# A change to a kernel

A Trainium2 kernel in raw Bass. Each change is traced through the code before it is run; then its result is given, and at the end why.

## The inputs

From the reference program:

~~~python
D_MODEL = 1024
BATCH = 1
SEQ = 512
DEPTH = 2
HEAD_DIM = 64
N_HEADS_A = 8
N_HEADS_B = 8
N_KV_HEADS_B = 2
DILATED_BRANCHES = ((128, 1), (512, 4), (2048, 16))
WINDOW_B = 128
REL_BUCKETS = 32
REL_MAX_DIST = 1024
N_REL_HEADS = N_HEADS_A + N_HEADS_B
D_ATTN_IN = (3 * N_HEADS_A + N_HEADS_B + 2 * N_KV_HEADS_B) * HEAD_DIM
D_ATTN_OUT = (N_HEADS_A + N_HEADS_B) * HEAD_DIM
RWKV_HEAD = 64
RWKV_HEADS = D_MODEL // RWKV_HEAD
DECAY_LORA = 64
AAA_LORA = 64
GATE_LORA = 128
D_FF = 4 * D_MODEL
N_ATTN_LAYERS = (DEPTH + 1) // 2
N_RWKV_LAYERS = DEPTH // 2
NORM_EPS = 1e-6
GN_EPS = 64e-5
NEG_INF = -1e30
F32 = jnp.float32
DEPTH_2 = 1
PLE_DIM = 256
S5_WIDTH = 512
S5_GROUP = 16
S5_GROUPS = S5_WIDTH // S5_GROUP
S5_STATE = 64
S5_DT_MIN = 1e-3
S5_DT_MAX = 1e-1
LRU_WIDTH = 1280
LRU_HEADS = 10
LRU_HEAD_DIM = LRU_WIDTH // LRU_HEADS
LRU_C = 8.0
CONV_WIDTH = 4
IN_COLS = 2 * S5_WIDTH + 2 * LRU_WIDTH + 2 * D_MODEL
_drawn_inputs = setup_inputs
def setup_inputs(seed=0):
    out = dict(first_inputs(seed))
    for name, value in second_inputs(seed + 1).items():
        if name != "x":
            out[name + "_2"] = value
    return out
def setup_inputs(seed=0):
    import zlib
    import numpy as np
    out = dict(_drawn_inputs(seed))
    spreads = {}
    factors = {'attn_sink': 8.0,
     'rk_gn_b': 4.613,
     'rk_w1': 5.709,
     'rk_w2': 6.013,
     's5_a_re_2': 64.0,
     's5_a_im_2': 37.576,
     's5_log_dt_2': 45.056,
     's5_b_re_2': 52.864,
     's5_b_im_2': 54.632,
     's5_c_re_2': 52.768,
     's5_c_im_2': 51.952,
     'conv_b_2': 5.697,
     'lru_b_a_2': 44.761,
     'lru_b_x_2': 8.0,
     'g_post_2': 2.849}
    for name, (base, spread) in spreads.items():
        noise = np.random.default_rng([zlib.crc32(name.encode()), seed]).standard_normal(out[name].shape)
        drawn = base * np.exp(spread * noise) if base else spread * noise
        out[name] = __import__('jax').numpy.asarray(drawn.astype(out[name].dtype))
    for name, factor in factors.items():
        out[name] = (out[name] * factor).astype(out[name].dtype)
    return out
~~~

## The kernel

This version passes the check below. Parts that the changes do not touch are left out, as marked.

~~~python
from contextlib import ExitStack
import numpy as np
import concourse.bass as bass
from concourse import mybir
P = 128
SEQ = 512
D = 1024
DT = D // P
FF = 4 * D
FT = FF // P
HEAD = 64
NORM_EPS = 1e-6
GN_EPS = 64e-5
NEG = -1e30
ARENA = 30800
UPB = 8
RING = 4
AHEAD = 2
BLOCK = UPB * P
CH = 64
# ... lines 21 to 24 left out
XT = S5W // P
LRUW = 1280
LT = LRUW // P
# ... lines 28 to 36 left out
PAD = SEQ + 2
# ... lines 38 to 43 left out
DENSE = [
    ("qk", 13, DT), ("v", 5, DT), ("attn_out", DT, DT),
    ("up0a", FT // 2, DT), ("down0a", DT, FT // 2), ("up0b", FT // 2, DT), ("down0b", DT, FT // 2),
    ("lora_w", 1, DT), ("lora_a", 1, DT), ("lora_g", 2, DT),
    ("r", DT, DT), ("k", DT, DT), ("rv", DT, DT), ("o", DT, DT),
    ("up1a", FT // 2, DT), ("down1a", DT, FT // 2), ("up1b", FT // 2, DT), ("down1b", DT, FT // 2),
# ... lines 50 to 56 stand in the diff
    for name, n, k in DENSE:
        first_block[name], first_tile[name] = len(last_tile), tile
        units = n * k
        for b in range(-(-units // UPB)):
            last = min(units, (b + 1) * UPB) - 1
            last_tile.append(tile + last // k + 1)
            split += name in SPLIT
# ... lines 64 to 66 left out
FIRST_BLOCK, FIRST_TILE, LAST_TILE, SPLIT_COUNT = plan()
# ... lines 68 to 87 left out
def constants():
# ... lines 89 to 101 left out
    def level(rows_first, l):
        w = 1 << l
        same = (row // (2 * w)) == (col // (2 * w))
        low, high = (row, col) if rows_first else (col, row)
# ... lines 106 to 128 left out
def program(nc, t, out, stop=None):
    ctx = ExitStack()
    with ctx:
        def sb(name, width):
            return ctx.enter_context(nc.sbuf_tensor(name, [P, width], F32))
        sems = {}
        def sem(name):
            if name not in sems:
                sems[name] = ctx.enter_context(nc.semaphore(name))
            return sems[name]
        def rounded(name, buf, width, first=0):
            return nc.alloc_sbuf_tensor_at(name, [P, width], F32R, offset=nc.lookup_mloc(buf).addr + 4 * first)
        ring = sb("ring", RING * BLOCK)
        ring_lo = rounded("ring_lo", ring, RING * BLOCK)
        ring_hi = ctx.enter_context(nc.sbuf_tensor("ring_hi", [P, RING * BLOCK], F32R))
        h = sb("h", DT * SEQ)
        u = sb("u", DT * PAD)
        u_lo = rounded("u_lo", u, DT * PAD)
# ... lines 147 to 153 left out
        arena = sb("arena", ARENA)
        ps = ctx.enter_context(nc.psum_tensor("ps", [P, 8 * SEQ], F32))
        lines_dram = nc.dram_tensor("bias_lines", [16, 2 * SEQ], F32)
        top = [0]
# ... lines 158 to 162 left out
        def take_rounded(name, width):
            take(width)
            return rounded(name, arena, width, top[0] - width)
        def take_parts(name, width):
            value, low = take(width), rounded(name + "_lo", arena, width, top[0] - width)
            return value, low, take_rounded(name + "_hi", width)
        def bank(b, width=SEQ):
            return ps[:, b * SEQ:b * SEQ + width]
        def tile(buf, i):
            return buf[:, bass.ts(i, SEQ)]
        def u_tile(i, shift=0):
            return u[:, bass.ds(i * PAD + 1 + shift, SEQ)]
        def u_lo_tile(i):
            return u_lo[:, bass.ds(i * PAD + 1, SEQ)]
# ... lines 177 to 180 left out
        def square_tile(n, x):
            return u_tile(x) if n % 2 else sq[:, x % 2 * SEQ:(x % 2 + 1) * SEQ]
# ... lines 183 to 189 left out
        def derived(at, n=1):
            return der[:, at:at + n]
        wbuf = take(DT * SEQ)
        stage0 = top[0]
# ... lines 194 to 196 left out
        attnT = take(DT * SEQ)
# ... lines 198 to 202 left out
        pt_sb = [take(SEQ) for _ in range(2)]
        o_tok = [take(P) for _ in range(2)]
# ... lines 205 to 216 stand in the diff
        kk = take(DT * SEQ)
        kTr = take(DT * SEQ)
# ... lines 219 to 222 left out
        pair0 = top[0]
        mixb = [take(DT * SEQ) for _ in range(2)]
        top[0] = pair0
        spare = [u[:, n * SEQ:(n + 1) * SEQ] for n in range(DT)]
        spare += [take(SEQ) for _ in range((ARENA - top[0]) // SEQ - 2)]
        names = ["al", "ro", "ka", "be", "kd", "g", "L", "Ma", "Mb", "Mr", "T", "TT", "X", "LM"]
        R = [dict(zip(names, spare[len(names) * d:])) for d in range(2)]
        vt, v_st = sq[:, 0:SEQ], sq[:, SEQ:2 * SEQ]
        st_w = [take(CH) for _ in range(2)]
        st_u = [take(CH) for _ in range(2)]
        st_s = [[take(CH) for _ in range(2)] for _ in range(2)]
# ... lines 234 to 239 stand in the diff
        gs = take(DT * SEQ)
        gl = take(DT * SEQ)
        lrux = take(LT * LPAD)
        free0 = [take(SEQ) for _ in range((ARENA - top[0]) // SEQ)]
        sgt = free0[0:2]
        s5b = u[:, 0:2 * ST * P]
        free1 = [tile(wbuf, n) for n in range(DT)] + free0
        V = [dict(zip(["A", "B", "S", "C", "v1", "v2", "v3", "v4"], free1[8 * n:])) for n in range(2)]
        conv = [u[:, n * SEQ:(n + 1) * SEQ] for n in range(DT)] + [tile(s5x, n) for n in range(2)]
        rate = [tile(wbuf, n) for n in range(DT)] + [tile(s5x, n) for n in range(2, 4)]
        i_t, root, fa, fb = free0[0:2], free0[2:4], free0[4:6], free0[6:8]
        pT = s5g[:, 0:2 * SEQ]
        def tmp(n):
            return arena[:, tmp0 + n * ST:tmp0 + (n + 1) * ST]
        y_ready, y_taken = sem("y_ready"), sem("y_taken")
        landed = [sem(f"weights_landed_{s}") for s in range(RING)]
        block = ctx.enter_context(nc.Block())
        @block.sync
        def _(sp):
            def stream(first, end):
                b = first
                while b < end:
                    step, m = None, 1
                    while b >= RING and b + RING * (m + 1) <= end:
                        now = [LAST_TILE[b + RING * m + j - RING] for j in range(RING)]
                        was = [LAST_TILE[b + RING * (m - 1) + j - RING] for j in range(RING)]
# ... lines 266 to 269 left out
                    if m >= 2:
                        with sp.Fori(0, m) as i:
                            for j in range(RING):
                                sp.wait_ge(y_ready, i * step + LAST_TILE[b + j - RING])
                                slot = (b + j) % RING
                                sp.dma_start(ring[:, slot * BLOCK:(slot + 1) * BLOCK],
                                             t["wall"][bass.ds(i * RING + b + j, 1)].rearrange("a p n -> (a p) n")
                                             ).then_inc(landed[slot], 16)
                        b += RING * m
                    else:
                        if b >= RING:
                            sp.wait_ge(y_ready, LAST_TILE[b - RING])
                        slot = b % RING
                        sp.dma_start(ring[:, slot * BLOCK:(slot + 1) * BLOCK], t["wall"][b]).then_inc(landed[slot], 16)
# ... lines 284 to 322 left out
        def _(pe):
            def dense(name, rhs, steps=1, rhs_ready=None, first=0, count=None):
                n, k = SHAPE[name]
                per = n // steps
                b0, t0 = FIRST_BLOCK[name], FIRST_TILE[name]
                def step(i):
                    for j in range(per):
                        if t0 + j >= 2:
                            pe.wait_ge(y_taken, i * per + (t0 + j - 1))
                        for x in range(k):
                            unit = j * k + x
                            b = b0 + unit // UPB
                            if unit % UPB == 0 or x == 0:
                                if name in SPLIT:
                                    pe.wait_ge(sem("weights_split"), i * (per * k // UPB) + SPLIT_COUNT[b])
                                else:
                                    rounds = per * k // UPB // RING if steps > 1 else 0
                                    pe.wait_ge(landed[b % RING], i * (16 * rounds) + 16 * (b // RING + 1))
                            if rhs_ready is not None:
                                rhs_ready(j, x)
                            at = (b % RING) * BLOCK + unit % UPB * P
                            if name in SPLIT:
                                high, low = rhs(x)
                                y, w_hi, w_lo = bank((t0 + j) % 2), ring_hi[:, at:at + P], ring_lo[:, at:at + P]
                                nc.tensor.matmul(y, w_hi, high, start=x == 0, stop=False)
                                nc.tensor.matmul(y, w_hi, low, start=False, stop=False)
                                mm = nc.tensor.matmul(y, w_lo, high, start=False, stop=x == k - 1)
                                continue
                            mm = nc.tensor.matmul(bank((t0 + j) % 2), ring[:, at:at + P], rhs(x),
                                                  start=x == 0, stop=x == k - 1)
                        mm.then_inc(y_ready, 1)
                if steps == 1:
                    step(0)
                else:
                    assert per % 2 == 0 and per * k % (UPB * RING) == 0
                    with pe.Fori(0, steps) as i:
                        step(i)
            def mean_square(n):
                for x in range(DT):
                    pe.wait_ge(sem("sq_ready"), DT * n + x + 1)
                    if x == 0 and n:
# ... lines 364 to 371 stand in the diff
                mm = nc.tensor.matmul(bank(5 + half)[0:16, :], rel_sb, onehot[:, half * SEQ:(half + 1) * SEQ],
                                      start=True, stop=True)
# ... lines 374 to 392 stand in the diff
                def place(n):
# ... lines 394 to 413 left out
                def values(n):
# ... lines 415 to 418 left out
                    for x in range(4):
                        at = x * 640 + e * HEAD
                        v = vtok[:, bass.ds(i * P + at, HEAD)] if half == 0 else vtok[:, at + 512:at + 512 + HEAD]
                        mm = nc.tensor.matmul(bank(6 + n % 2, HEAD),
                                              pt_sb[n % 2][:, x * P:(x + 1) * P], v, start=x == 0, stop=x == 3)
                    mm.then_inc(sem("o_ready"), 1)
                def turn_out(m):
                    pe.wait_ge(sem("o_taken"), i * 16 + (2 * m + 2))
                    if m >= 2:
                        pe.wait_ge(sem("ot_taken"), i * 8 + m)
                    nc.tensor.transpose(bank(m % 2, P), o_tok[m % 2], const("ident")
                                        ).then_inc(sem("ot_ready"), 1)
                pe.wait_ge(sem("ot_taken"), i * 8 + 1)
# ... lines 432 to 440 left out
                        turn_out((n - 3) // 2)
# ... lines 442 to 456 stand in the diff
            mlp(0, 2)
# ... lines 458 to 460 left out
            for m, (name, waits) in enumerate([("lora_w", 1), ("lora_a", 1), ("lora_g", 1), ("r", 1), ("k", 1), ("rv", 1)]):
                dense(name, lambda x: tile(mixb[m % 2], x),
# ... lines 463 to 472 left out
            def each(out, lhsT, rhs):
                pe.nop(nofuse=True)
                for c in range(NCH):
                    for e in range(2):
                        rows, at = slice(e * HEAD, (e + 1) * HEAD), slice(c * CH, (c + 1) * CH)
                        mm = nc.tensor.matmul(out[rows, at], lhsT[rows, at], rhs[rows, at], start=True, stop=True)
                return mm
            def each_turned(out, a):
                pe.nop(nofuse=True)
                for c in range(NCH):
                    for e in range(2):
                        rows, at = slice(e * HEAD, (e + 1) * HEAD), slice(c * CH, (c + 1) * CH)
                        mm = nc.tensor.matmul(out[rows, at], a[rows, at], const("eye", 0, CH)[rows, :],
                                              start=True, stop=True)
                return mm
            with pe.Fori(0, DT) as i:
# ... lines 489 to 493 left out
                A, B, C, O = [[bank(4 * d + x) for d in range(2)] for x in range(4)]
# ... lines 495 to 520 left out
                for l in range(1, LEVELS):
# ... lines 522 to 527 left out
                    for d in range(2):
                        n = 2 * (l - 1) + d
                        pe.wait_ge(sem("x_taken"), i * 10 + (n + 1))
                        mm = each(B[d], R[d]["TT"], R[d]["X"])
                        if l < LEVELS - 1:
                            mm = each(C[d], R[d]["X"], R[d]["TT"])
                        mm.then_inc(sem("dt_ready"), 1)
                for j in range(NCH):
                    for d in range(2):
                        n = 2 * j + d
                        c = j if d == 0 else NCH - 1 - j
                        at = slice(c * CH, (c + 1) * CH)
# ... lines 540 to 544 left out
                        for e in range(2):
                            rows = slice(e * HEAD, (e + 1) * HEAD)
                            mm = nc.tensor.matmul(A[d][rows, 0:CH], R[d]["Ma"][rows, at], vt[rows, at],
                                                  start=True, stop=j == 0)
                            if j:
                                mm = nc.tensor.matmul(A[d][rows, 0:CH], R[d]["al"][rows, at], st_s[d][j % 2][rows, :],
                                                      start=False, stop=True)
                        mm.then_inc(sem("w_ready"), 1)
                    for d in range(2):
                        n = 2 * j + d
                        c = j if d == 0 else NCH - 1 - j
                        at = slice(c * CH, (c + 1) * CH)
                        pe.wait_ge(sem("w_taken"), i * 16 + (n + 1))
                        pe.nop(nofuse=True)
                        for e in range(2):
                            rows = slice(e * HEAD, (e + 1) * HEAD)
                            mm = nc.tensor.matmul(B[d][rows, 0:CH], R[d]["T"][rows, at], st_w[d][rows, :],
                                                  start=True, stop=True)
                        mm.then_inc(sem("u_ready"), 1)
                    for d in range(2):
                        n = 2 * j + d
                        c = j if d == 0 else NCH - 1 - j
                        at = slice(c * CH, (c + 1) * CH)
                        pe.wait_ge(sem("u_taken"), i * 16 + (n + 1))
                        pe.nop(nofuse=True)
                        if j < NCH - 1:
                            for e in range(2):
# ... lines 572 to 574 left out
                                mm = nc.tensor.matmul(C[d][rows, 0:CH], R[d]["ka"][rows, at], vt[rows, at],
                                                      start=False, stop=True)
                            mm.then_inc(sem("s_ready_rw"), 1)
                        for e in range(2):
                            rows = slice(e * HEAD, (e + 1) * HEAD)
                            nc.tensor.matmul(O[d][rows, at], st_u[d][rows, :], R[d]["Mb"][rows, at],
                                             start=True, stop=False)
                            mm = nc.tensor.matmul(O[d][rows, at], vt[rows, at], R[d]["Mr"][rows, at],
                                                  start=False, stop=j == 0)
                            if j:
                                mm = nc.tensor.matmul(O[d][rows, at], st_s[d][j % 2][rows, :], R[d]["ro"][rows, at],
                                                      start=False, stop=True)
                        mm.then_inc(sem("o_ready_rw"), 1)
# ... lines 588 to 599 left out
            dense("o", lambda x: tile(rT, x))
            mean_square(5)
            if stop == "rwkv":
                return
            mlp(1, 6)
# ... lines 605 to 614 stand in the diff
                pe.wait_ge(sem("s5_turned"), 2 * (j + 1))
                m, rows = j // 4, slice(j % 4 * 32, j % 4 * 32 + 32)
# ... lines 617 to 631 left out
            dense("glu", lambda x: tile(s5x, x),
                  rhs_ready=lambda j, x: pe.wait_ge(sem("gelu_ready"), x + 1) if j == 0 else None)
            dense("w_bs", lambda x: tile(s5g, x),
                  rhs_ready=lambda j, x: pe.wait_ge(sem("s5_gated"), x + 1) if j == 0 else None)
            t0, b0 = FIRST_TILE["lru"], FIRST_BLOCK["lru"]
            for n in range(2 * LT):
                pe.wait_ge(y_taken, t0 + n - 1)
                if n % UPB == 0:
                    b = b0 + n // UPB
                    pe.wait_ge(landed[b % RING], 16 * (b // RING + 1))
                at = ((b0 + n // UPB) % RING) * BLOCK + n % UPB * P
                pe.wait_ge(sem("conv_ready"), n // 2 + 1)
                nc.tensor.matmul(bank((t0 + n) % 2), ring[:, at:at + P], conv[n // 2], start=True, stop=True
                                 ).then_inc(y_ready, 1)
            dense("w_bl", lambda x: tile(lrug, x),
                  rhs_ready=lambda j, x: pe.wait_ge(sem("lru_gated"), x + 1) if j == 0 else None)
            dense("w_out", lambda x: tile(gs, x),
# ... lines 649 to 651 left out
            dense("ple", lambda x: pT[:, x * SEQ:(x + 1) * SEQ])
            dense("gate", lambda x: tile(h, x),
                  rhs_ready=lambda j, x: pe.wait_ge(sem("h_ready"), 4 * DT + x + 1) if j == 0 else None)
        @block.scalar
        def _(act):
# ... lines 657 to 659 left out
                nc.scalar.activation(square_tile(n, x), src, ACT.Square).then_inc(sem("sq_ready"), 1)
            def split_high(b, i=0, step=0):
# ... lines 662 to 667 stand in the diff
                    act.wait_ge(sem("normed"), DT * n)
                nc.scalar.activation(rstd[:, :], bank(7), ACT.Sqrt, bias=const("eps", 0, 1)).then_inc(sem("rms_ready"), 1)
            def pre_norm(n):
                for x in range(DT):
                    if n == 0:
                        act.wait_ge(sem("x_loaded"), 16)
                    else:
# ... lines 675 to 682 stand in the diff
                root_mean(n)
            def take_tile(name, x, dst, func=ACT.Copy, **kw):
                act.wait_ge(y_ready, FIRST_TILE[name] + x + 1)
                nc.scalar.activation(dst, bank((FIRST_TILE[name] + x) % 2), func, **kw).then_inc(y_taken, 1)
# ... lines 687 to 695 left out
            act.wait_ge(sem("lam_abs"), 1)
            nc.scalar.activation(tmp(10)[:, 0:LT], tmp(9)[:, 0:LT], ACT.Exp, scale=-1.0).then_inc(sem("lam_exp"), 1)
# ... lines 698 to 708 stand in the diff
                    head = (2 * i + n % 2) if n < 8 else (i + 8 + 4 * (n % 2))
                    act.wait_ge(sem("max_ready"), i * 16 + (n + 1))
# ... lines 711 to 717 left out
                def output(n):
# ... lines 719 to 723 left out
                    nc.scalar.activation(o_tok[m % 2][:, n % 2 * HEAD:(n % 2 + 1) * HEAD],
                                         bank(6 + n % 2, HEAD), ACT.Copy,
                                         scale=small[:, 16 + r:17 + r]).then_inc(sem("o_taken"), 1)
                def turned(m):
                    act.wait_ge(sem("ot_ready"), i * 8 + (m + 1))
                    at = m % 4 * P + (4 * SEQ if m >= 4 else 0)
                    nc.scalar.activation(attnT[:, bass.ds(i * SEQ + at, P)], bank(m % 2, P)[:, ::-1],
                                         ACT.Copy).then_inc(sem("ot_taken"), 1)
# ... lines 732 to 736 left out
                        turned((n - 5) // 2)
                output(14)
# ... lines 739 to 745 stand in the diff
                act.wait_ge(sem("out_stored"), 16)
            if stop == "attn":
                finish()
                return
            def mlp(n, first_norm):
# ... lines 751 to 759 stand in the diff
                        for j in range(8):
                            split_high(b0 + j + AHEAD, i, 8)
# ... lines 762 to 764 left out
                            at = bass.ds(i * (8 * SEQ) + j * SEQ, SEQ)
                            nc.scalar.activation(mid_hi[:, at], mid[:, at], ACT.Copy).then_inc(sem("mid_high"), 1)
                    t0, b0 = FIRST_TILE[f"down{n}{part}"], FIRST_BLOCK[f"down{n}{part}"]
                    for x in range(DT):
                        for b in range(b0 + 2 * x + AHEAD, b0 + 2 * x + 2 + AHEAD):
                            if half == 0 or b < b0 + 2 * DT:
                                split_high(b)
                        if half == 0:
                            act.wait_ge(y_ready, t0 + x + 1)
                            nc.scalar.activation(tile(wbuf, x), bank((t0 + x) % 2), ACT.Copy).then_inc(y_taken, 1)
                        else:
                            act.wait_ge(y_taken, t0 + x + 1)
                            squares(first_norm + 1, x, tile(wbuf, x))
                root_mean(first_norm + 1)
# ... lines 779 to 784 left out
            for m, c in enumerate([1, 4, 5, 0, 2, 3]):
# ... lines 786 to 788 left out
                for x in range(DT):
                    if m == 0:
                        act.wait_ge(sem("normed"), 4 * DT + x + 1)
                    at = MU0 + c * DT + x
# ... lines 793 to 818 left out
            with act.Fori(0, DT) as i:
# ... lines 820 to 828 left out
                for d in range(2):
                    act.wait_ge(sem("z_ready"), i * 6 + (5 + d))
                    nc.scalar.activation(R[d]["g"], bank(4 + d), ACT.Copy).then_inc(sem("z_taken"), 1)
# ... lines 832 to 839 left out
                for ready, _, name, d in copies:
                    act.wait_ge(sem("scores_ready"), i * 15 + ready)
                    src = bank(4 * d + (2 if name == "ka" else 1))
                    nc.scalar.activation(R[d][name], src, ACT.Copy).then_inc(sem("copied_a"), 1)
                act.wait_ge(sem("scores_ready"), i * 15 + 15)
                nc.scalar.activation(vt, bank(3), ACT.Copy).then_inc(sem("copied_a"), 1)
                for n in range(2 * (LEVELS - 1)):
                    act.wait_ge(sem("x_ready"), i * 10 + (n + 1))
                    nc.scalar.activation(R[n % 2]["X"], bank(4 * (n % 2)), ACT.Copy).then_inc(sem("x_taken"), 1)
                for n in range(2 * NCH):
                    act.wait_ge(sem("w_ready"), i * 16 + (n + 1))
                    nc.scalar.activation(st_w[n % 2], bank(4 * (n % 2), CH), ACT.Copy).then_inc(sem("w_taken"), 1)
                for d in range(2):
                    act.wait_ge(sem("o_ready_rw"), i * 16 + (15 + d))
                    nc.scalar.activation(R[d]["L"], bank(4 * d + 3), ACT.Copy).then_inc(sem("o_copied"), 1)
# ... lines 855 to 861 left out
            take_out("o", 5, kTr)
            if stop == "rwkv":
                finish()
                return
            mlp(1, 6)
# ... lines 867 to 879 stand in the diff
                    if len(gated) >= 2:
# ... lines 881 to 886 left out
                if name == "s5x":
                    nc.scalar.activation(tile(s5x, x), src, ACT.Copy).then_inc(y_taken, 1)
                elif name == "lrux":
                    nc.scalar.activation(lrux[:, x * LPAD + CONV - 1:(x + 1) * LPAD], src, ACT.Copy).then_inc(y_taken, 1)
# ... lines 891 to 896 left out
                nc.scalar.activation(v["S"], v["A"], ACT.Sin, scale=TWO_PI).then_inc(sem("s5_sine"), 1)
# ... lines 898 to 902 left out
            t0 = FIRST_TILE["glu"]
# ... lines 904 to 926 left out
            take_out("w_out", 9)
# ... lines 928 to 939 left out
        def _(dve):
            V_ = nc.vector
            steps = [0]
            def link(ins):
                steps[0] += 1
                ins.then_inc(sem("param_step"), 1)
                dve.wait_ge(sem("param_step"), steps[0])
            def normalise(n, g, x_of, out_of):
# ... lines 948 to 950 left out
                for x in range(DT):
                    V_.scalar_tensor_tensor(out=out_of(x), in0=x_of(x), scalar=col(g[0], g[1] + x), in1=rstd[:, :],
# ... lines 953 to 958 stand in the diff
            dve.wait_ge(sem("lines_ready"), 1)
            for half in range(2):
                at = slice(half * SEQ, (half + 1) * SEQ)
                V_.tensor_tensor(line_sb[:, at], bank(5 + half)[0:16, :], line_const[:, at], ALU.add
# ... lines 963 to 973 left out
            for part in TURN_PARTS:
                link(STT(out=th, in0=tmp(3), scalar=-part, in1=th, op0=ALU.mult, op1=ALU.add))
# ... lines 976 to 981 left out
            link(TT(derived(PHL, ST), tmp(4), derived(PHH, ST), ALU.subtract))
# ... lines 983 to 1013 left out
            link(TT(cout[:, :, 0, :], ca, cb, ALU.subtract))
# ... lines 1015 to 1034 left out
            link(TT(mu0, cs("mu_prev", 6 * DT), cs("mu_next", 6 * DT), ALU.add))
            TS(mu0, mu0, -1.0, 1.0, ALU.mult, ALU.add).then_inc(sem("mu_ready"), 1)
# ... lines 1037 to 1042 stand in the diff
                    head = (2 * i + e) if n < 8 else (i + 8 + 4 * e)
                    r = n % 4
# ... lines 1045 to 1067 left out
                for n in range(16):
                    biased(n)
                    if n >= 1:
                        denominator(n - 1)
# ... lines 1072 to 1085 stand in the diff
                        for j in range(8):
                            at = bass.ds(i * (8 * SEQ) + j * SEQ, SEQ)
                            dve.wait_ge(sem("relu_ready"), i * 8 + (done + j + 1))
                            TT(mid[:, at], bank((t0 + j) % 2), relu[j % 2], ALU.mult).then_inc(y_taken, 1)
                            dve.wait_ge(sem("mid_high"), i * 8 + (done + j + 1))
                            TT(mid_lo[:, at], mid[:, at], mid_hi[:, at].bitcast(F32), ALU.subtract).then_inc(sem("mid_split"), 1)
                t0 = FIRST_TILE[f"down{n}b"]
                for x in range(DT):
                    dve.wait_ge(y_ready, t0 + x + 1)
                    TT(tile(wbuf, x), tile(wbuf, x), bank((t0 + x) % 2), ALU.add).then_inc(y_taken, 1)
                post_norm(first_norm + 1, ("norm_g", (g + 1) * DT))
# ... lines 1097 to 1100 left out
            dve.wait_ge(sem("normed"), 5 * DT)
            dve.wait_ge(sem("pads_zeroed"), 2)
            for m, c in enumerate([1, 4, 5, 0, 2, 3]):
                for x in range(DT):
                    dve.wait_ge(sem("mix_started"), m * DT + x + 1)
                    STT(out=tile(mixb[m % 2], x), in0=u_tile(x, -1), scalar=col("mu_prev", c * DT + x),
                        in1=tile(mixb[m % 2], x), op0=ALU.mult, op1=ALU.add).then_inc(sem("mix_half"), 1)
                for x in range(DT):
                    dve.wait_ge(sem("mix_half"), m * DT + x + 1)
                    STT(out=tile(mixb[m % 2], x), in0=u_tile(x, 1), scalar=col("mu_next", c * DT + x),
# ... lines 1111 to 1122 left out
            with dve.Fori(0, DT) as i:
                def ends(a, d):
                    return chunks(a)[:, :, CH - 1] if d == 0 else chunks(a)[:, :, 0]
                for d in range(2):
                    r = R[d]
                    dve.wait_ge(sem("z_taken"), i * 6 + (1 + d))
                    src, dst = (r["al"], r["ro"]) if d == 0 else (r["al"][:, ::-1], r["ro"][:, ::-1])
                    V_.tensor_tensor_scan(dst, const("carry", 0, SEQ), src, 0.0, ALU.mult, ALU.add
                                          ).then_inc(sem("decay_scanned"), 1)
                for d in range(2):
                    r = R[d]
                    dve.wait_ge(sem("decay_scanned"), i * 2 + (d + 1))
                    TT(r["al"], r["ro"], r["al"], ALU.subtract).then_inc(sem("decay_summed"), 1)
# ... lines 1136 to 1194 left out
                for d in range(2):
                    dve.wait_ge(sem("mean_ready"), i * 2 + (d + 1))
                    TT(R[d]["L"], R[d]["L"], bank(4 * d), ALU.subtract).then_inc(sem("o_centered"), 1)
# ... lines 1198 to 1212 left out
            mlp(1, 6, 6)
# ... lines 1214 to 1219 stand in the diff
                dst = tile(s5g, n - XT) if n < 2 * XT else tile(lrug, n - 2 * XT - LT)
                dve.wait_ge(sem("silu_sigmoid"), gates + 1)
                if n in (XT, 2 * XT + LT):
                    dve.wait_ge(y_taken, t0 + n)
                TT(dst, bank((t0 + n) % 2), sgt[gates % 2], ALU.mult).then_inc(y_taken, 1)
                gates += 1
            def phase(j):
# ... lines 1227 to 1230 left out
                else:
                    dve.wait_ge(y_taken, FIRST_TILE["glu"])
# ... lines 1233 to 1235 left out
                link(TT(a, a, b, ALU.subtract))
                link(STT(out=a, in0=iota, scalar=der[:, PHL + j:PHL + j + 1], in1=a, op0=ALU.mult, op1=ALU.add))
                link(TS(b, a, ROUND, -ROUND, ALU.add, ALU.add))
                TT(a, a, b, ALU.subtract).then_inc(sem("s5_phase"), 1)
# ... lines 1240 to 1312 left out
        def _(pool):
            G = nc.gpsimd
            up = u[:, :].rearrange("p (t n) -> p t n", t=DT)
            G.memset(up[:, :, 0:1], 0.0).then_inc(sem("pads_zeroed"), 1)
            G.memset(up[:, :, PAD - 1:PAD], 0.0).then_inc(sem("pads_zeroed"), 1)
            G.memset(small[:, 48:49], 0.0).then_inc(sem("ot_taken"), 1)
            G.memset(small[:, 49:50], 0.0).then_inc(sem("pair_done"), 1)
            def split_low(b, i=0, step=0):
                slot = slice(b % RING * BLOCK, (b % RING + 1) * BLOCK)
                pool.wait_ge(sem("weights_high"), i * step + SPLIT_COUNT[b])
                G.tensor_tensor(ring_lo[:, slot], ring[:, slot], ring_hi[:, slot].bitcast(F32), ALU.subtract
                                ).then_inc(sem("weights_split"), 1)
            def split_stream(first, end):
                assert (end - first) % RING == 0
                with pool.Fori(0, (end - first) // RING) as i:
                    for j in range(RING):
                        split_low(first + j, i, RING)
            def add_out(n, buf=wbuf):
# ... lines 1331 to 1336 stand in the diff
                G.tensor_copy(k_st, kT[:, bass.ts(i, SEQ)]).then_inc(sem("k_staged"), 1)
# ... lines 1338 to 1343 stand in the diff
            split_stream(FIRST_BLOCK["up0a"], FIRST_BLOCK["lora_w"])
            add_out(3)
# ... lines 1346 to 1374 left out
                    G.tensor_tensor(chunks(r["TT"]), chunks(r["L"]), mask("level", d * LEVELS), ALU.mult
                                    ).then_inc(sem("tt_masked"), 1)
                    pool.wait_ge(sem("tt_masked"), i * 2 + (1 + d))
                    G.tensor_tensor(chunks(r["TT"]), chunks(r["TT"]), eye, ALU.add).then_inc(sem("t_started"), 1)
# ... lines 1379 to 1399 left out
            split_stream(FIRST_BLOCK["up1a"], FIRST_BLOCK["w_in"])
# ... lines 1401 to 1406 stand in the diff
            for j in range(ST):
# ... lines 1408 to 1411 left out
                G.tensor_tensor(v["v3"], v["v3"], v["v4"], ALU.subtract).then_inc(sem("s5_back"), 1)
# ... lines 1413 to 1418 left out
                G.tensor_tensor(v["v1"], v["v1"], v["v2"], ALU.subtract).then_inc(sem("s5_turned"), 1)
# ... lines 1420 to 1436 left out
def tiles(a):
    return np.ascontiguousarray(a.reshape(-1, P, a.shape[1]).transpose(1, 0, 2).reshape(P, -1))
def lay_out(**inputs):
# ... lines 1440 to 1444 left out
    qk = np.concatenate([wi[:, 0:na], wi[:, 3 * na:4 * na][:, order], wi[:, na:2 * na], wi[:, 4 * na:4 * na + P]], axis=1)
# ... lines 1446 to 1448 left out
    glu = a["w_glu_2"][0]
    glu = np.concatenate([glu[:, o + x * P:o + (x + 1) * P] for x in range(XT) for o in (S5W, 0)], axis=1)
    lru = np.stack([w[0, n] for n in range(LT) for w in (a["lru_w_a_2"], a["lru_w_x_2"])])[:, None]
    w_in = units(a["w_in_2"][0])
# ... lines 1453 to 1460 left out
        for part, at in (("a", slice(0, half)), ("b", slice(half, FF))):
# ... lines 1462 to 1508 left out
~~~

## The check

Each version is built for the chip and then run in the instruction-level simulator with its race detector on. The run must end, and the outputs must be finite and agree with the reference within bounds. A version can fail by a data race, a semaphore race, a deadlock, NaN or inf, wrong values, a read of memory that it has not written, or a refusal by the build. The simulator fills memory that was never written with NaN and refuses most reads of bytes that still belong to an earlier tile.

## Change 1, to the kernel above

~~~diff
--- before.py
+++ after.py
@@ -50,7 +50,7 @@
     ("w_in", 40, DT), ("w_in_end", 2 * XT + 2 * LT + 2 * DT - 40, DT), ("glu", 2 * XT, XT), ("w_bs", DT, XT),
     ("lru", 2 * LT, 1), ("w_bl", DT, LT), ("w_out", DT, DT), ("ple", DT, PLE // P), ("gate", DT, DT),
 ]
-SPLIT = {"up0a", "down0a", "up0b", "down0b", "up1a", "down1a", "up1b", "down1b"}
+SPLIT = {"qk", "v", "attn_out", "w_in", "w_in_end", "up0a", "down0a", "up0b", "down0b", "up1a", "down1a", "up1b", "down1b"}
 def plan():
     first_block, first_tile, last_tile, split_count = {}, {}, [], []
     tile = split = 0
@@ -205,12 +205,15 @@
         line_sb, line_const = attnT[0:16, 0:2 * SEQ], attnT[0:16, 2 * SEQ:4 * SEQ]
         rel_sb, onehot = attnT[0:32, 4 * SEQ:4 * SEQ + 16], attnT[0:32, 5 * SEQ:7 * SEQ]
         bias0 = stage0 + (DT + 5 + DT) * SEQ + 4 * 640
+        attn_u_hi = take_rounded("attn_u_hi", DT * SEQ)
+        attnT_lo = rounded("attnT_lo", arena, DT * SEQ, bias0 - DT * SEQ)
+        attnT_hi = rounded("attnT_hi", arena, DT * SEQ, top[0] - DT * SEQ)
         s5_in = arena[:, bias0:bias0 + ST * 64]
         s5_t = [arena[:, bias0 + ST * (64 + 32 * n):bias0 + ST * (96 + 32 * n)] for n in range(2)]
         tmp0 = bias0 + ST * 128
         top[0] = stage0
         mid, mid_lo, mid_hi = take_parts("mid", FT // 2 * SEQ)
-        u_hi = take_rounded("mlp_u_hi", DT * SEQ)
+        mlp_u_hi = take_rounded("mlp_u_hi", DT * SEQ)
         relu = [take(SEQ) for _ in range(2)]
         top[0] = stage0
         rT = wbuf
@@ -234,6 +237,7 @@
         st_p = [take(CH) for _ in range(2)]
         p_end = [take(NCH) for _ in range(2)]
         top[0] = stage0
+        in_u_hi = rounded("in_u_hi", arena, DT * SEQ)
         s5x = take(XT * SEQ)
         s5g = take(XT * SEQ)
         lrug = take(LT * SEQ)
@@ -364,8 +368,8 @@
                         pe.wait_ge(sem("rms_ready"), n)
                     nc.tensor.matmul(bank(7), const("mean"), square_tile(n, x),
                                      start=x == 0, stop=x == DT - 1).then_inc(sem("sq_used"), 1)
-            def normed_tile(n):
-                return lambda j, x: pe.wait_ge(sem("normed"), DT * n + x + 1) if j == 0 else None
+            def split_tile(n):
+                return lambda j, x: pe.wait_ge(sem("u_split"), DT * n + x + 1) if j == 0 else None
             pe.wait_ge(sem("rel_loaded"), 16)
             pe.wait_ge(sem("onehot_loaded"), 16)
             for half in range(2):
@@ -374,19 +378,23 @@
             mm.then_inc(sem("lines_ready"), 1)
             pe.wait_ge(sem("consts_loaded"), 16)
             mean_square(0)
-            dense("qk", u_tile, rhs_ready=normed_tile(0))
+            dense("qk", lambda x: (tile(attn_u_hi, x), u_lo_tile(x)), rhs_ready=split_tile(0))
             t0, b0 = FIRST_TILE["v"], FIRST_BLOCK["qk"]
             for j in range(5):
                 pe.wait_ge(y_taken, t0 + j - 1)
                 first = SHAPE["qk"][0] * DT + j * DT
                 b = b0 + first // UPB
-                pe.wait_ge(landed[b % RING], 16 * (b // RING + 1))
+                pe.wait_ge(sem("weights_split"), SPLIT_COUNT[b])
                 for tok in range(4):
                     for x in range(DT):
                         at = (b % RING) * BLOCK + x * P
-                        mm = nc.tensor.matmul(bank((t0 + j) % 2)[:, tok * P:(tok + 1) * P],
-                                              u[:, x * PAD + 1 + tok * P:x * PAD + 1 + (tok + 1) * P],
-                                              ring[:, at:at + P], start=x == 0, stop=x == DT - 1)
+                        y = bank((t0 + j) % 2)[:, tok * P:(tok + 1) * P]
+                        high = attn_u_hi[:, x * SEQ + tok * P:x * SEQ + (tok + 1) * P]
+                        low = u_lo[:, x * PAD + 1 + tok * P:x * PAD + 1 + (tok + 1) * P]
+                        w_hi, w_lo = ring_hi[:, at:at + P], ring_lo[:, at:at + P]
+                        nc.tensor.matmul(y, high, w_hi, start=x == 0, stop=False)
+                        nc.tensor.matmul(y, high, w_lo, start=False, stop=False)
+                        mm = nc.tensor.matmul(y, low, w_hi, start=False, stop=x == DT - 1)
                 mm.then_inc(y_ready, 1)
             pe.wait_ge(y_taken, FIRST_TILE["attn_out"])
             with pe.Fori(0, 4) as i:
@@ -442,15 +450,16 @@
                 values(15)
                 turn_out(7)
             pe.wait_ge(sem("ot_taken"), 33)
-            dense("attn_out", lambda x: tile(attnT, x))
+            dense("attn_out", lambda x: (tile(attnT_hi, x), tile(attnT_lo, x)),
+                  rhs_ready=lambda j, x: pe.wait_ge(sem("attn_split"), x + 1) if j == 0 else None)
             mean_square(1)
             if stop == "attn":
                 return
             def mlp(n, first_norm):
                 mean_square(first_norm)
                 for half, part in enumerate("ab"):
-                    dense(f"up{n}{part}", lambda x: (tile(u_hi, x), u_lo_tile(x)), steps=2, rhs_ready=lambda j, x: (
-                        pe.wait_ge(sem("u_split"), DT * n + x + 1) if j == 0 else None))
+                    dense(f"up{n}{part}", lambda x: (tile(mlp_u_hi, x), u_lo_tile(x)), steps=2,
+                          rhs_ready=split_tile(n + 1))
                     dense(f"down{n}{part}", lambda x: (tile(mid_hi, x), tile(mid_lo, x)), steps=4, rhs_ready=lambda j, x: (
                         pe.wait_ge(sem("mid_split"), FT * n + FT // 2 * half + x + 1) if j == 0 else None))
                 mean_square(first_norm + 1)
@@ -605,10 +614,8 @@
             if stop == "mlp1":
                 return
             mean_square(8)
-            for x in range(DT):
-                pe.wait_ge(sem("normed"), DT * 8 + x + 1)
-            dense("w_in", u_tile, steps=5)
-            dense("w_in_end", u_tile)
+            dense("w_in", lambda x: (tile(in_u_hi, x), u_lo_tile(x)), steps=5, rhs_ready=split_tile(3))
+            dense("w_in_end", lambda x: (tile(in_u_hi, x), u_lo_tile(x)))
             pe.wait_ge(sem("s5b_landed"), 16)
             pe.wait_ge(y_taken, FIRST_TILE["glu"])
             def s5_out(j):
@@ -662,6 +669,10 @@
                 slot = slice(b % RING * BLOCK, (b % RING + 1) * BLOCK)
                 act.wait_ge(landed[b % RING], i * (16 * step // RING) + 16 * (b // RING + 1))
                 nc.scalar.activation(ring_hi[:, slot], ring[:, slot], ACT.Copy).then_inc(sem("weights_high"), 1)
+            def split_u_high(n, u_hi):
+                for x in range(DT):
+                    act.wait_ge(sem("normed"), n * DT + x + 1)
+                    nc.scalar.activation(tile(u_hi, x), u_tile(x), ACT.Copy).then_inc(sem("u_high"), 1)
             def root_mean(n):
                 act.wait_ge(sem("sq_used"), DT * (n + 1))
                 if n:
@@ -675,8 +686,10 @@
                         act.wait_ge(sem("h_ready"), (n // 2 - 1) * DT + x + 1)
                     squares(n, x, tile(h, x))
                 root_mean(n)
-            def take_out(name, n, dst=wbuf):
+            def take_out(name, n, dst=wbuf, splits=False):
                 for x in range(DT):
+                    if splits and x + AHEAD < DT:
+                        split_high(FIRST_BLOCK[name] + x + AHEAD)
                     act.wait_ge(y_ready, FIRST_TILE[name] + x + 1)
                     squares(n, x, bank((FIRST_TILE[name] + x) % 2))
                     nc.scalar.activation(tile(dst, x), bank((FIRST_TILE[name] + x) % 2), ACT.Copy).then_inc(y_taken, 1)
@@ -698,11 +711,17 @@
             act.wait_ge(sem("lines_summed"), 2)
             act.dma_start(lines_dram[:, :], line_sb).then_inc(sem("lines_stored"), 16)
             pre_norm(0)
-            for x in range(DT):
+            for b in range(AHEAD):
+                split_high(b)
+            split_u_high(0, attn_u_hi)
+            for x in range(DT):
+                split_high(x + AHEAD)
                 take_tile("qk", x, tile(qT, x), scale=float(HEAD) ** -0.5)
             for x in range(5):
+                split_high(DT + x + AHEAD)
                 take_tile("qk", DT + x, tile(kT, x))
             for x in range(5):
+                split_high(DT + 5 + x + AHEAD)
                 take_tile("v", x, vtok.rearrange("p (t n) -> p t n", t=4)[:, :, x * P:(x + 1) * P])
             with act.Fori(0, 4) as i:
                 def exponent(n):
@@ -739,7 +758,9 @@
                 turned(6)
                 output(15)
                 turned(7)
-            take_out("attn_out", 1)
+            for x in range(DT):
+                nc.scalar.activation(tile(attnT_hi, x), tile(attnT, x), ACT.Copy).then_inc(sem("attn_high"), 1)
+            take_out("attn_out", 1, splits=True)
             def finish():
                 act.wait_ge(sem("h_ready"), {"attn": 8, "mlp": 16, "rwkv": 24, "mlp1": 32}[stop])
                 act.dma_start(out, h[:, :]).then_inc(sem("out_stored"), 16)
@@ -751,9 +772,7 @@
                 for b in range(AHEAD):
                     split_high(FIRST_BLOCK[f"up{n}a"] + b)
                 pre_norm(first_norm)
-                for x in range(DT):
-                    act.wait_ge(sem("normed"), first_norm * DT + x + 1)
-                    nc.scalar.activation(tile(u_hi, x), u_tile(x), ACT.Copy).then_inc(sem("u_high"), 1)
+                split_u_high(first_norm, mlp_u_hi)
                 for half, part in enumerate("ab"):
                     t0, b0 = FIRST_TILE[f"up{n}{part}"], FIRST_BLOCK[f"up{n}{part}"]
                     with act.Fori(0, 2) as i:
@@ -867,13 +886,18 @@
             if stop == "mlp1":
                 finish()
                 return
+            for b in range(AHEAD):
+                split_high(FIRST_BLOCK["w_in"] + b)
             pre_norm(8)
+            split_u_high(8, in_u_hi)
             tiles = ([("s5x", x) for x in range(XT)] + [("s5g", x) for x in range(XT)]
                      + [("lrux", x) for x in range(LT)] + [("lrug", x) for x in range(LT)]
                      + [("gs", x) for x in range(DT)] + [("gl", x) for x in range(DT)])
             t0 = FIRST_TILE["w_in"]
             gated = []
             for n, (name, x) in enumerate(tiles):
+                if n + AHEAD < len(tiles):
+                    split_high(FIRST_BLOCK["w_in"] + n + AHEAD)
                 act.wait_ge(y_ready, t0 + n + 1)
                 src = bank((t0 + n) % 2)
                 if name in ("s5g", "lrug"):
@@ -953,6 +977,10 @@
                                             op0=ALU.mult, op1=ALU.mult).then_inc(sem("normed"), 1)
             def pre_norm(n, g):
                 normalise(n, g, lambda x: tile(h, x), u_tile)
+            def split_u_low(n, u_hi):
+                for x in range(DT):
+                    dve.wait_ge(sem("u_high"), n * DT + x + 1)
+                    TT(u_lo_tile(x), u_tile(x), tile(u_hi, x).bitcast(F32), ALU.subtract).then_inc(sem("u_split"), 1)
             def post_norm(n, g, buf=wbuf):
                 normalise(n, g, lambda x: tile(buf, x), lambda x: tile(buf, x))
             dve.wait_ge(sem("line_const_loaded"), 16)
@@ -1037,6 +1065,7 @@
             link(TS(der[:, OMKA:OMKA + DT], cs("k_a", DT), -1.0, 1.0, ALU.mult, ALU.add))
             V_.tensor_copy(small[:, 40:41], der[:, OMKA:OMKA + 1]).then_inc(sem("s5c_ready"), 1)
             pre_norm(0, ("norm_g", 0))
+            split_u_low(0, attn_u_hi)
             with dve.Fori(0, 4) as i:
                 def biased(n):
                     half, qi, e = n // 8, n % 8 // 2, n % 2
@@ -1072,14 +1101,15 @@
                         turned(n - 1)
                 denominator(15)
                 turned(15)
+            for x in range(DT):
+                dve.wait_ge(sem("attn_high"), x + 1)
+                TT(tile(attnT_lo, x), tile(attnT, x), tile(attnT_hi, x).bitcast(F32), ALU.subtract).then_inc(sem("attn_split"), 1)
             post_norm(1, ("norm_g", DT))
             if stop == "attn":
                 return
             def mlp(n, first_norm, g):
                 pre_norm(first_norm, ("norm_g", g * DT))
-                for x in range(DT):
-                    dve.wait_ge(sem("u_high"), n * DT + x + 1)
-                    TT(u_lo_tile(x), u_tile(x), tile(u_hi, x).bitcast(F32), ALU.subtract).then_inc(sem("u_split"), 1)
+                split_u_low(n + 1, mlp_u_hi)
                 for half, part in enumerate("ab"):
                     t0, done = FIRST_TILE[f"up{n}{part}"], n * FT + half * FT // 2
                     with dve.Fori(0, 2) as i:
@@ -1214,6 +1244,7 @@
             if stop == "mlp1":
                 return
             pre_norm(8, ("g_pre", 0))
+            split_u_low(3, in_u_hi)
             t0 = FIRST_TILE["w_in"]
             gates = 0
             for n in list(range(XT, 2 * XT)) + list(range(2 * XT + LT, 2 * XT + 2 * LT)):
@@ -1331,6 +1362,8 @@
                 for x in range(DT):
                     pool.wait_ge(sem("normed"), n * DT + x + 1)
                     G.tensor_tensor(tile(h, x), tile(h, x), tile(buf, x), ALU.add).then_inc(sem("h_ready"), 1)
+            for b in range(FIRST_BLOCK["attn_out"] + AHEAD):
+                split_low(b)
             with pool.Fori(0, 4) as i:
                 pool.wait_ge(y_taken, FIRST_TILE["attn_out"])
                 pool.wait_ge(sem("ot_taken"), i * 8 + 1)
@@ -1338,6 +1371,8 @@
                 for half in range(2):
                     by_block = qT[:, bass.ds(i * SEQ + half * 4 * SEQ, SEQ)].rearrange("p (b s) -> p b s", s=P)
                     G.tensor_copy(q_st[half].rearrange("p (b s) -> p b s", s=P)[:, :, ::-1], by_block).then_inc(sem("q_staged"), 1)
+            for b in range(FIRST_BLOCK["attn_out"] + AHEAD, FIRST_BLOCK["up0a"]):
+                split_low(b)
             add_out(1)
             if stop == "attn":
                 return
@@ -1401,6 +1436,7 @@
             add_out(7)
             if stop == "mlp1":
                 return
+            split_stream(FIRST_BLOCK["w_in"], FIRST_BLOCK["glu"])
             pool.wait_ge(sem("rms_ready"), 9)
             pool.wait_ge(y_ready, FIRST_TILE["w_in"])
             G.memset(lrux.rearrange("p (t n) -> p t n", t=LT)[:, :, 0:CONV - 1], 0.0).then_inc(sem("conv_zeroed"), 1)
~~~

### Trace

1. Hunks, in order.
- `SPLIT` gains qk, v, attn_out, w_in and w_in_end, so `SPLIT_COUNT` shifts.
- New arena views: `attn_u_hi`, `attnT_lo`, `attnT_hi`, renamed `mlp_u_hi`, and `in_u_hi` at arena offset 0.
- PE: `split_tile` replaces `normed_tile`. qk, v, attn_out, w_in and w_in_end use three products per unit, with waits on `weights_split`, `u_split` and `attn_split`. The eight waits on `normed` before w_in go.
- ACT: adds `split_u_high`, interleaved `split_high`, and the `attnT_hi` copies that increment `attn_high`.
- DVE: adds `split_u_low` and the attnT low parts (`attn_split`).
- Pool: adds `split_low` for the attention blocks and `split_stream` for w_in.

2. Block counts. qk has 13*8/8 = 13 blocks, v 5 and attn_out 8, so attn_out starts at block 18 and up0a at 26. `SPLIT_COUNT[b]` is b+1 for b < 26. ACT splits 0 and 1, then 2..9 (x+2), 10..14 (8+x+2) and 15..19 (13+x+2). `take_out(..., splits=True)` splits 18+x+2 = 20..25 for x = 0..5. Then `mlp(0, 2)` starts at 26. Pool splits 0..19, then 20..25, then up0a onward. The orders agree, with no block missing or doubled.

3. Does the ring deadlock? Block b may land after tile b-4. ACT wants block x+2 before it takes tile x, so it needs tile x-2, already taken. At the v end, x = 4, it wants block 19, which needs tile 15, and tile 16 has just been taken. Pool needs only `weights_high`. PE waits for `weights_split` before each unit group, so its completion covers both ACT's and Pool's reads of the slot before the DMA reuses it. The ring closes.

4. v products. Block is 13+j, slot `(b % RING) * BLOCK` plus x*P. `high` is 128 tokens of `attn_u_hi` as stationary operand and `w_hi` is 128 columns moving; the output is 128 columns of one bank. The order start on the first product, stop on the third at x = 7 is a sound group. The four tok groups run one after another on disjoint columns. The `u_split` waits were passed in qk at j == 0.

5. Counts of `u_high` and `u_split`. Attention raises them to 8, mlp 0 to 16, mlp 1 to 24 and w_in to 32. `split_tile(0)`, `split_tile(n + 1)` and `split_tile(3)` match, as do `split_u_low(0)`, `(n + 1)` and `(3)`. `split_u_high(first_norm, ...)` waits on `normed` with the norm index 0, 2, 6, 8. For w_in the removed waits are implied by `u_split`.

6. Layout of attnT. bias0 - 4096 = stage0 + 10752 + 2560 - 4096 = stage0 + 9216. If the three omitted lines before attnT take q (4096), k (2560) and v (2560), attnT begins at stage0 + 9216, so `attnT_lo` lies exactly on it. `attnT_hi` is `top[0] - DT * SEQ`, the same bytes as `attn_u_hi`. That is dead after v: PE waits `y_taken` to `FIRST_TILE["attn_out"]` before attention. The takes between are left out, so the space total cannot be formed.

7. `in_u_hi` covers arena columns 0..4095, the place of wbuf if that is the first take. Is wbuf still being read by `add_out(7)`? ACT's write waits on `normed` above 64, which follows `rms_ready` 9, which follows squares that waited for `h_ready` 25..32. So Pool's reads are over. Later wbuf use in `phase` has `dve.wait_ge(y_taken, FIRST_TILE["glu"])`. No conflict.

8. w_in ring. There are 40 + 4 = 44 tiles and 44 blocks; 44 % 4 = 0 satisfies the assert. In `dense` with steps=5, per*k//UPB = 8, so the wait is i*8 + `SPLIT_COUNT[b]`. ACT splits n+2 while below 44. Pool's memset of the lrux pads now follows all 44 splits; ACT's printed lrux branch takes the tile with no `conv_zeroed` wait, so no cycle shows.

9. The attnT copies on ACT. The writer is ACT itself: in `turned(m)`, `nc.scalar.activation(attnT[:, bass.ds(i * SEQ + at, P)], ...).then_inc(sem("ot_taken"), 1)`. Directly after the loop, whose body ends `turned(6)`, `output(15)`, `turned(7)`, the new code reads `tile(attnT, x)` with no wait. Is some order inherited from another engine?

10. Follow i = 3. Pool gives `ot_taken` its first 1. PE's `turn_out(m)` waits `ot_taken` >= 24 + m for m >= 2, which means turned(0..m-2) of this trip are complete. ACT's `turned(7)` waits `ot_ready` 32, raised by transpose 7, which needed `ot_taken` 31: completions through turned(5). Turned(6) and turned(7) would need `ot_taken` 32 and 33. Only PE waits for 33, before attn_out, and the new ACT copies wait for nothing from PE.

11. Which bytes? For m = 6 and 7, `at` is (m % 4)*128 + 2048 = 2304 and 2432; with i*SEQ = 1536 the columns are 3840..3967 and 3968..4095. Both lie in tile 7 (3584..4095), which the x = 7 copy reads. Does ACT's queue order close it? The VectorE page of the Trainium skill says a same-engine read after write is not made safe by issue order: it reports stale reads, a ScalarE case included, and says AWS's compiler treats such an edge as needing a semaphore. Seven copies stand between, which may hide stale data in values. They contain no wait, so they supply no semaphore order.

12. The kernel's own style agrees: `link` waits on its own increment after each DVE step, DVE waits on `decay_scanned`, and Pool waits on `tt_masked`, each for its own prior write. The printed hunk runs unbroken from `turned(7)` to the copy, so no omitted line can hold the wait.

13. DVE's in-place low part waits `attn_high` x+1, so it follows ACT's read of that tile. PE waits `attn_split`. Those new edges are ordered; only the ACT write-to-read edge is open.

14. Weighing: ring counts, semaphore totals and aliases hold on the printed lines. One gap is there on every schedule: ACT reads attnT tile 7 with turned(6) and turned(7) unordered by any semaphore. The race detector should report this before later stages; values might well be right. A residual chance of passing lies in the detector treating ACT's queue as ordered at that distance. Forecast: a data race on attnT.

Verdict before the run: it fails with a data race (chance of passing: 13 in 100).

### Result

The version failed with a data race.

~~~text
RaceCondition: Single-core race (core 0)
READ(arena) without proper synchronization with prior op WRITE(arena) which is Activation instruction #286, but this READ is only synchronized with Activation instructions through #285.
Prior Instruction I-7038 : ACT Activation out=[dt.float32@arena_set:R[Activation_tmp_7036][[30800, 128], [1, 128]]] in=[dt.float32@ps_set+639:[[4096, 128], [-1, 128]], 0, 1, 0] func=ActivationFunctionType.Copy  update:S[ot_taken]++1
Current Instruction I-7048 : ACT Activation out=[dt.float32r@attnT_hi_53_set+3584:[[4096, 128], [1, 512]]] in=[dt.float32@arena_set+16896:[[30800, 128], [1, 512]], 0, 1, 0] func=ActivationFunctionType.Copy  update:S[attn_high]++1
~~~

## Trying a fix

Steps 9 to 11 found this fault. I-7038 reads bank 1 reversed at `ps_set+639`: it is `turned(7)`. I-7048 is the x = 7 copy, reading `arena_set+16896`. ACT needs its own `ot_taken` at 33, Pool's 1 plus 32; one wait before the copies serves every tile.

~~~diff
--- before.py
+++ after.py
@@ -759,4 +759,5 @@
                 output(15)
                 turned(7)
+            act.wait_ge(sem("ot_taken"), 33)
             for x in range(DT):
                 nc.scalar.activation(tile(attnT_hi, x), tile(attnT, x), ACT.Copy).then_inc(sem("attn_high"), 1)
~~~

The count 33 is reached only when all 32 `turned` writes and Pool's first increment are complete, and PE already waits for the same total, so the wait can end and orders every attnT write before the copies. No later event feeds it, so no cycle arises. The remaining risk is a fault hidden behind this one: the arena views over left-out takes, or the w_in stage where `in_u_hi` covers wbuf. The printed ring and semaphore counts agree. Chance of passing: 80 in 100.

The patched version passed the check.

The pass confirms that the missing order on `ot_taken` was the fault the check reported, and that nothing behind it fails there; the patched version was not run on a chip. The patch cures the fault and keeps the whole change. It orders slightly more than the fault asks: the copies for x = 0 to 6 now also wait for `turned(7)`, though a wait before the x = 7 copy alone would do.

## Why change 1 failed

The rule, from the message, is that issue order on one engine does not order a read after a write. Before the change PE was the reader, behind `pe.wait_ge(sem("ot_taken"), 33)`. The VectorE page agrees with the rule, but says one intervening DVE op removes the measured hazard. Here seven copies intervene, on ScalarE, so harm on a chip is not settled (not run).

The trace in hindsight. Steps 9 to 11 decided it. Step 14 is false in "turned(6) and turned(7) unordered by any semaphore": the message has ACT synchronized through #285, and `turned(6)` comes earlier, covered because transpose 7 waited for `o_taken` 64, a wait that step 10 left out. Only `turned(7)` was open. Step 11 left out that the VectorE page lets one intervening DVE op remove the hazard. Step 6 guessed at omitted takes; the message's 16896 - 3584 = 13312 confirms the offset if `stage0` is 4096. The pass of the patched version settles the ring and count doubts of steps 2 to 8 for the simulator.

To carry over. When a change makes an engine read a buffer that it wrote itself, check that an explicit drain of that engine stands between the writes and the read, or that some wait before the read can be met only after every write to those bytes has completed. The wait may be on the write's own increment, or on one that follows from it through another engine. A wait that stood before the old reader on another engine does not cover the new one.
